# Two-stage transformer stack with gated feed-forward, mixing and attention layers

A Trainium2 kernel in raw Bass, and a series of changes to it. Each change is traced through the code, then its result is given.

Each weight panel passes through a two-slot pipeline: the scalar engine copies `raw` into `w_hi`, GpSimd subtracts to form `w_lo`, and the tensor engine multiplies with both parts in `three`, signalling `panel_done`. Activations are split into high and low parts in the same way, and each norm takes its mean square from a constant matmul, a guess from the scalar engine and one Newton step on the Vector engine. `mixer1` first runs the units of `MIX_UNITS` through PSUM banks 0 to 3, then a software-pipelined attention loop over 16 units, four per head. In that loop scores use banks 0 to 3, transposes banks 4 and 5, and head outputs and their sums banks 6 and 7. Every engine runs its own queue, and explicit semaphore counts order all sharing of buffers and banks.

## The inputs

The reference program's inputs, by name, type and shape:

~~~text
x: float32 [1, 512, 1024]
ffn1_norm: float32 [2, 1024]
ffn1_w_gate: float32 [2, 1024, 2816]
ffn1_w_up: float32 [2, 1024, 2816]
ffn1_w_down: float32 [2, 2816, 1024]
mix_norm: float32 [2, 1024]
w_in: float32 [2, 1024, 2048]
pool_w: float32 [2, 4, 64, 64]
pool_scale: float32 [2, 256]
fourier_w: float32 [2, 256, 256]
lam_q1: float32 [2, 64]
lam_k1: float32 [2, 64]
lam_q2: float32 [2, 64]
lam_k2: float32 [2, 64]
attn_head_norm: float32 [2, 512]
w_out: float32 [2, 1024, 1024]
ffn2_norm: float32 [2, 1024]
ffn2_w_gate: float32 [2, 1024, 2816]
ffn2_w_up: float32 [2, 1024, 2816]
ffn2_w_down: float32 [2, 2816, 1024]
final_norm: float32 [1024]
mem_2: float32 [1, 256, 1024]
norm_g_2: float32 [2, 1024]
w_in_2: float32 [2, 1024, 3584]
w_out_2: float32 [2, 1024, 1024]
mem_norm_g_2: float32 [2, 1024]
w_mem_kv_2: float32 [2, 1024, 512]
qk_g_2: float32 [2, 6, 64]
~~~

## The kernel

This version passes the check below. Parts that the changes do not touch are left out, as marked.

~~~python
from contextlib import ExitStack
import math
import numpy as np
import concourse.bass as bass
from concourse import mybir
F32 = mybir.dt.float32
F32R = mybir.dt.float32r
ALU = mybir.AluOpType
ACT = mybir.ActivationFunctionType
AX_X = mybir.AxisListType.X
P = 128
D = 1024
T = 512
KB = D // P
TB = T // P
LAYERS = 2
FF = 2816
FB = FF // P
PANEL = 2048
EPS = 1e-6
MASKED = -1e30
UP_PANELS = FB
DOWN_PANELS = FB // 2
FFN_PANELS = UP_PANELS + DOWN_PANELS
MIX_PANELS = 12
OUT_PANELS = 4
LAYER1_PANELS = 2 * FFN_PANELS + MIX_PANELS + OUT_PANELS
GROUPS = 8
LAYER2_PANELS = 2 * GROUPS + OUT_PANELS
BASE2 = LAYERS * LAYER1_PANELS
ALL_PANELS = BASE2 + LAYERS * LAYER2_PANELS
SPARE_PANELS = 2
DOWN_ORDER = [4, 5, 6, 7, 0, 1, 2, 3]
DONE_ORDER = [0, 1, 4, 5, 6, 7, 2, 3]
SUM_BANK = 4
HEADS1 = 4
UNITS1 = HEADS1 * TB
SLOPES = [2.0 ** (-8.0 * (i + 1) / HEADS1) for i in range(HEADS1)]
PAD = 8
WINDOWS = (2, 4, 8, 16)
TOE = 2 * T - P
G_FFN1, G_MIX, G_FFN2, G_POOL, G_HEAD, G_KEEP, G_LAM, NV1 = 0, 8, 16, 24, 26, 30, 31, 32
G_NORM, G_MEM, G_QK, NV2 = 0, 8, 16, 32
C_ID, C_MEAN, C_HALF, C_HEAD, C_ROT = range(5)
NC = 5 * P + 1
MIX_ORDER = (
# ... lines 47 to 56 left out
MIX_UNITS = [(kind, c, i % 4, ends) for i, (kind, c, ends) in enumerate(MIX_ORDER)]
NORMED = "afqkv"
NU = len(MIX_UNITS)
NORMED_BEFORE = [sum(u[0] in NORMED for u in MIX_UNITS[:i]) for i in range(NU + 1)]
READY_BEFORE = [sum(u[3] is None for u in MIX_UNITS[:i]) for i in range(NU + 1)]
READY1 = READY_BEFORE[NU]
UNITS2 = 64
PAIR_UNITS = 2 * TB
# ... lines 65 to 75 left out
LAG_TR = 3
LAG_OUT = 4
LAG_GATE = 5
def lagged(here, before, s, lag):
    i = s - lag
    if i < 0:
        return (before, before.n + i) if before else None
    return (here, i) if here and i < here.n else None
def run_stages(l, fori, step, producer):
    def stage(here, before, produce):
        for s in range(here.n if here else LAG_GATE + 1):
            step(here, before, s, produce)
# ... lines 88 to 142 left out
def build(nc, x, mem, stream, vecs1, vecs2, final_g, lamv, consts, dist, masks, recip, rope, out):
    ctx = ExitStack()
    with ctx:
        def sb(name, shape, dt=F32, stack=ctx):
            return stack.enter_context(nc.sbuf_tensor(name, shape, dt))
        def sem(name):
            return ctx.enter_context(nc.semaphore(name))
# ... lines 150 to 175 left out
        def const(i):
            return cst[:, i * P:(i + 1) * P]
# ... lines 178 to 226 left out
        ps = ctx.enter_context(nc.psum_tensor("ps", [P, 8, 512], F32))
# ... lines 228 to 295 left out
        def slot(ap, p):
            return ap[:, p % 2, :]
# ... lines 298 to 313 left out
        def _(gp):
            with gp.Fori(0, (ALL_PANELS + SPARE_PANELS) // 2) as i:
                for s in range(2):
                    gp.wait_ge(hi_split, 2 * i + s + 1)
                    gp.tensor_tensor(w_lo[:, s, :], raw[:, s, :], w_hi[:, s, :].bitcast(F32),
                                     ALU.subtract).then_inc(lo_split, 1)
        @block.tensor
        def _(pe):
            def three(dst, l_hi, l_lo, r_hi, r_lo, first, last):
                pe.matmul(dst, l_hi, r_hi, start=first, stop=False)
                pe.matmul(dst, l_hi, r_lo, start=False, stop=False)
                return pe.matmul(dst, l_lo, r_hi, start=False, stop=last)
            def sum_squares(n):
                pe.wait_ge(x_ready, 8 * n + DONE_ORDER.index(SUM_BANK) + 1)
                for i in range(KB):
                    add_square(n, i)
            def panel(p):
                pe.wait_ge(lo_split, p + 1)
            def add_square(n, i):
                pe.wait_ge(square_ready, 8 * n + i + 1)
                pe.matmul(ps[:, SUM_BANK, :], const(C_MEAN), sq[:, i % 2, :],
                          start=(i == 0), stop=(i == KB - 1)).then_inc(sum_step, 1)
# ... lines 336 to 352 left out
            def up(p, c, s):
                panel(p)
                w = [t[:, s, :].rearrange("p (k g n) -> p k g n", k=KB, g=2) for t in (w_hi, w_lo)]
                for k in range(KB):
                    for g in range(2):
                        mm = three(ps[:, 2 * (c % 2) + g, :], w[0][:, k, g, :], w[1][:, k, g, :],
                                   h_hi[:, k, :], h_lo[:, k, :], k == 0, k == KB - 1)
                mm.then_inc(panel_done, 1)
            def down(p, d, s, F, first=False, last=False):
# ... lines 362 to 375 left out
                mm.then_inc(panel_done, 1)
            def feed_forward(n, F, p0, odd):
                first_panel(n, p0, odd)
                up(p0 + 1, 1, 1 - odd)
                with pe.Fori(1, FB // 2) as i:
                    for c in range(2):
                        pe.wait_ge(gate_up_out, FB * F + 2 * i + c - 1)
                        up(p0 + 2 * i + c, c, (odd + c) % 2)
                pd = p0 + UP_PANELS
                pe.wait_ge(hid_ready, FB * F + 2)
                down(pd, 0, odd % 2, F, first=True)
                with pe.Fori(0, (DOWN_PANELS - 3) // 2) as i:
                    for e in range(2):
                        down(pd + 1 + 2 * i + e, 1 + 2 * i + e, (odd + 1 + e) % 2, F)
                for d in (DOWN_PANELS - 2, DOWN_PANELS - 1):
                    down(pd + d, d, (odd + d) % 2, F, last=(d == DOWN_PANELS - 1))
            def project_out(p0, odd, ready):
                for j in range(OUT_PANELS):
                    panel(p0 + j)
                    w = [t[:, (odd + j) % 2, :].rearrange("p (k g n) -> p k g n", k=KB, g=2) for t in (w_hi, w_lo)]
                    for g in range(2):
                        for k in range(KB):
                            if j == 0 and g == 0:
                                ready(k)
                            mm = three(ps[:, DONE_ORDER[2 * j + g], :], w[0][:, k, g, :], w[1][:, k, g, :],
                                       h_hi[:, k, :], h_lo[:, k, :], k == 0, k == KB - 1)
                        if g == 0:
                            mm.then_inc(out_ready, 1)
                    mm.then_inc(panel_done, 1)
            def mixer1(l, n, p0):
                lo0 = NU * l
                def finish(i, mm):
                    mm.then_inc(unit_ready if MIX_UNITS[i][3] is None else panel_done, 1)
                def free_bank(i):
                    pe.wait_ge(unit_lo, lo0 + i - 3)
                def feature_major(i, j):
                    panel(p0 + j)
# ... lines 413 to 442 left out
                for e in range(2):
# ... lines 444 to 452 left out
                    if e == 0:
                        mm.then_inc(panel_done, 1)
                i += 2
                for j in (9, 10):
# ... lines 457 to 475 left out
                for c in range(2):
                    free_bank(i)
                    pe.wait_ge(pooled, 2 * l + c + 1)
                    s = slice(512 + P * c, 512 + P * c + P)
                    mm = three(ps[:, MIX_UNITS[i][2], :], w_hi[:, 0, s], w_lo[:, 0, s],
                               m_hi[:, c, :], m_lo[:, c, :], True, True)
                    finish(i, mm)
                    i += 1
                pe.wait_ge(unit_lo, lo0 + NU)
                u0 = UNITS1 * l
                for s in range(UNITS1 + 6):
                    if s < UNITS1:
                        h, b = units1[s]
                        if s >= 2:
                            pe.wait_ge(s_max, u0 + s - 1)
                        for j in range(2):
                            r, c = slice(64 * j, 64 * j + 64), slice(P * b, P * b + P)
                            mm = three(ps[:, 2 * (s % 2) + j, :], q_hi[r, h, c], q_lo[r, h, c],
                                       k_hi[r, h, :], k_lo[r, h, :], True, True)
                        mm.then_inc(s_scores, 1)
                    if 3 <= s <= UNITS1 + 2:
                        u = s - 3
                        pe.wait_ge(s_att, u0 + u + 1)
                        if u >= 2:
                            pe.wait_ge(s_tlo, u0 + u - 1)
                        for kb in range(TB):
                            mm = pe.transpose(ps[:, 4 + u % 2, P * kb:P * kb + P],
                                              att1[:, u % 2, P * kb:P * kb + P], const(C_ID))
                        mm.then_inc(s_tr, 1)
                    if s >= 4 and (s - 4) % TB == TB - 1 and s - 4 < UNITS1:
                        h = (s - 4) // TB
                        pe.wait_ge(s_tlo, u0 + s - 3)
                        if h:
                            pe.wait_ge(s_oguess, HEADS1 * l + h)
                        for kb in range(TB):
                            c = slice(P * h, P * h + P)
                            mm = three(ps[:, 6 + h % 2, :], v_hi[:, kb, c], v_lo[:, kb, c],
                                       at_hi[:, kb, :], at_lo[:, kb, :], kb == 0, kb == TB - 1)
                        mm.then_inc(s_o, 1)
                    if s >= 5 and (s - 5) % TB == TB - 1 and s - 5 < UNITS1:
                        h = (s - 5) // TB
                        pe.wait_ge(s_osq, HEADS1 * l + h + 1)
                        if h:
                            pe.wait_ge(s_y, HEADS1 * l + h)
                        pe.matmul(ps[:, 7 - h % 2, :], const(C_HEAD), sq[:, 0, :],
                                  start=True, stop=True).then_inc(s_osum, 1)
                project_out(p0 + MIX_PANELS, 1,
                            lambda k: pe.wait_ge(s_y, HEADS1 * l + k - 3) if k >= 4 else None)
            def chunk_slices(s):
                return [t[:, s, :].rearrange("p (k g n) -> p k g n", k=KB, g=2) for t in (w_hi, w_lo)]
            def mem_group(G, p, act_hi, act_lo, width, busy):
                w_ = slice(0, width)
                for c in range(4):
                    busy[c]()
                    if c % 2 == 0:
                        panel(p + c // 2)
                    w = chunk_slices(c // 2)
                    for k in range(KB):
                        mm = three(ps[:, c, w_], w[0][:, k, c % 2, :], w[1][:, k, c % 2, :],
                                   act_hi[:, k, :], act_lo[:, k, :], k == 0, k == KB - 1)
                    mm.then_inc(panel_done if c % 2 else chunk_ready, 1)
                    if 1 <= c <= 2:
                        j = c - 1
                        pe.wait_ge(hn_in, 2 * G + j + 1)
                        pe.matmul(ps[:, 5 + 2 * j, w_], const(C_HALF), sq[:, j, w_],
                                  start=True, stop=True).then_inc(hn_mm, 1)
            def scores(stage, u):
                h, b = u // TB, u % TB
                r, c, w = slice(64 * (h % 2), 64 * (h % 2) + 64), slice(P * b, P * b + P), slice(0, stage.widths[u])
                if stage.memory:
                    k_split = km_hi[r, h // 2, w], km_lo[r, h // 2, w]
                else:
                    k_split = qk_hi[r, 1, w], qk_lo[r, 1, w]
                return three(ps[:, u % 2, w], qk_hi[r, h // 2, c], qk_lo[r, h // 2, c], *k_split, True, True)
# ... lines 550 to 599 left out
            def producer(l, gi, beside):
                G = GROUPS * l + gi
                p = BASE2 + LAYER2_PANELS * l + 2 * gi
                rot0 = 12 * l + 2 * (gi - 2)
                def rotate(j):
                    pe.matmul(ps[:, 6, :], const(C_ROT), xs[:, j, :], start=True, stop=True)
                    pe.matmul(ps[:, 7, :], const(C_HALF), sq[:, j, :], start=True, stop=True).then_inc(hn_mm, 1)
                def step(s):
                    if s > 7:
                        return
                    c = s // 2
                    if s == 0:
                        pe.wait_ge(v_in, 7 * l + gi - 1)
                    if s == 2:
                        pe.wait_ge(hn_in, 2 * G + 1)
                        pe.wait_ge(g_in, 7 * l + gi - 1)
                        rotate(0)
                    if s == 4:
                        pe.wait_ge(hn_in, 2 * G + 2)
                        pe.wait_ge(hn_ms, 2 * G + 1)
                        pe.wait_ge(hn_rot, rot0 + 1)
                        rotate(1)
                    if s == 6:
                        pe.wait_ge(hn_ms, 2 * G + 2)
                    if s % 4 == 0:
                        panel(p + s // 4)
                    w = chunk_slices(c // 2)
                    for k in range(4 * (s % 2), 4 * (s % 2) + 4):
                        mm = three(ps[:, 4 if c < 3 else 7, :], w[0][:, k, c % 2, :], w[1][:, k, c % 2, :],
                                   h_hi[:, k, :], h_lo[:, k, :], k == 0, k == KB - 1)
                    if s % 2:
                        mm.then_inc(panel_done if c % 2 else chunk_ready, 1)
                return step
            def stack2(l):
# ... lines 634 to 656 left out
            pe.matmul(ps[:, 7, 0:4], newt[0:64, 0, 0:P], hraw[0:64, 0, 0:4],
                      start=True, stop=True).then_inc(lam_mm, 1)
            with pe.Fori(0, LAYERS) as l:
                p0 = LAYER1_PANELS * l
# ... lines 661 to 672 left out
        def _(act):
            def split(p, s):
                act.wait_ge(raw_ready[s], 8 * (p - s) + 16)
                act.activation(w_hi[:, s, :], raw[:, s, :], ACT.Copy).then_inc(hi_split, 1)
            def split_after(p, s):
                act.wait_ge(panel_done, p + 1)
                split(p + 2, s)
            def guesses(src, width, done):
                w = slice(0, width)
                act.activation(guess[:, 0, w], src, ACT.Abs_reciprocal_sqrt, bias=eps)
                act.activation(ms[:, 0, w], src, ACT.Identity, bias=eps)
                act.drain()
                act.activation(newt[:, 0, w], guess[:, 0, w], ACT.Square).then_inc(done, 1)
            def pair_guesses(width):
                w = slice(0, width)
                act.activation(guess[:, :, w], ms[:, :, w], ACT.Abs_reciprocal_sqrt)
                act.drain()
                act.activation(newt[:, :, w], guess[:, :, w], ACT.Square).then_inc(hn_guess, 1)
            def norm(n):
                for i, m in enumerate(DONE_ORDER):
                    act.wait_ge(x_ready, 8 * n + i + 1)
                    if i >= 2:
                        act.wait_ge(sum_step, 8 * n + i - 1)
                    act.activation(sq[:, i % 2, :], x_sb[:, m, :], ACT.Square).then_inc(square_ready, 1)
                act.wait_ge(sum_step, 8 * n + 8)
                guesses(ps[:, SUM_BANK, :], T, guess_ready)
            def gained(n, last_panel, odd, h_free):
                gain = G_FFN1 if n[1] == 0 else G_MIX if n[1] == 1 else G_FFN2
                n = n[0]
                def square(i):
                    if i >= 2:
                        act.wait_ge(sum_step, 8 * n + i - 1)
                    act.activation(sq[:, i % 2, :], x_sb[:, DONE_ORDER[i], :], ACT.Square).then_inc(square_ready, 1)
                for i, m in enumerate(DONE_ORDER):
                    act.wait_ge(x_ready, 8 * n + i + 1)
                    if h_free and i < 2:
                        square(i)
                    if h_free and i == 2:
                        act.wait_ge(panel_done, last_panel + 1)
                    if h_free and i == 2:
                        for m2 in DONE_ORDER[:2]:
                            act.activation(h_hi[:, m2, :], x_sb[:, m2, :], ACT.Copy,
                                           scale=v1[:, gain + m2:gain + m2 + 1]).then_inc(h_hi_ready, 1)
                    if i >= 2 or not h_free:
                        act.activation(h_hi[:, m, :], x_sb[:, m, :], ACT.Copy,
                                       scale=v1[:, gain + m:gain + m + 1]).then_inc(h_hi_ready, 1)
                    if not h_free and i < 2:
                        square(i)
                if last_panel is not None:
                    split_after(last_panel, odd)
                for i in range(2, KB):
                    square(i)
                act.wait_ge(sum_step, 8 * n + KB)
                guesses(ps[:, SUM_BANK, :], T, guess_ready)
            def feed_forward(F, p0, odd):
                with act.Fori(0, FB // 2) as i:
                    for e in range(2):
                        act.wait_ge(gate_in, FB * F + 2 * i + e + 1)
                        act.activation(hraw[:, e, :], hraw[:, e, :], ACT.Silu).then_inc(silu_ready, 1)
                        act.wait_ge(panel_done, p0 + 2 * i + e + 1)
                        split(p0 + 2 * i + e + 2, (odd + e) % 2)
                pd = p0 + UP_PANELS
                with act.Fori(0, (DOWN_PANELS - 1) // 2) as i:
                    for e in range(2):
                        split_after(pd + 2 * i + e, (odd + e) % 2)
            def mixer1(l, p0):
                act.dma_start(dist_sb[:], dist).then_inc(in_mix, 16)
                act.dma_start(rec_sb[:].rearrange("p a n -> p (a n)"), recip).then_inc(in_mix, 16)
                for i, (kind, c, bank, ends) in enumerate(MIX_UNITS):
                    if kind == "yf" and c == 0:
                        split_after(p0 + 7, 0)
                    if kind in NORMED:
                        act.wait_ge(unit_in, NORMED_BEFORE[NU] * l + NORMED_BEFORE[i + 1])
                    elif ends is None:
                        act.wait_ge(unit_ready, READY1 * l + READY_BEFORE[i + 1])
                    else:
                        act.wait_ge(panel_done, p0 + ends + 1)
                    src, scale = hraw[:, i % 2, :] if kind in NORMED else ps[:, bank, :], 1.0
                    if kind == "a":
                        dst = apad[:, c, PAD:PAD + T]
                    elif kind in ("f", "yf"):
# ... lines 754 to 758 left out
                    elif kind == "v":
                        dst, src = v_hi[:, c % 4, 256 * (c // 4):256 * (c // 4) + 256], src[:, 0:256]
                    elif kind == "fc":
                        dst = fc_hi[:, c, :]
                    elif kind == "four":
                        dst = h_hi[:, 2 + c, :]
                    else:
                        dst, scale = h_hi[:, c, :], v1[:, G_POOL + c:G_POOL + c + 1]
                    act.activation(dst, src, ACT.Copy, scale=scale).then_inc(unit_hi, 1)
                    if ends is not None and (kind, c) != ("a", 0):
                        act.wait_ge(panel_done, p0 + ends + 1)
                        split(p0 + ends + 2, (ends + 1) % 2)
                def head_bias(h):
                    if h >= 2:
                        act.wait_ge(s_max, UNITS1 * l + TB * (h - 1))
                    act.activation(bias[:, h % 2, :], dist_sb[:], ACT.Copy, scale=-SLOPES[h]).then_inc(bias_ready, 1)
                u0 = UNITS1 * l
                act.wait_ge(in_mix, 32 * l + 32)
                head_bias(0)
                act.wait_ge(unit_lo, NU * l + NU)
                for s in range(UNITS1 + 7):
                    if s < UNITS1:
                        act.wait_ge(s_max, u0 + s + 1)
                        for j in range(2):
                            ins = act.activation(prob1[:, s % 2, j, :], prob1[:, s % 2, j, :], ACT.Exp,
                                                 bias=nmx[:, s % 2, j:j + 1], accum_out=ssum[:, s % 2, j:j + 1])
                        ins.then_inc(s_exp, 1)
                        if s % TB == 0 and s // TB + 1 < HEADS1:
                            head_bias(s // TB + 1)
                    if 3 <= s <= UNITS1 + 2:
                        u = s - 3
                        h, b = units1[u]
                        act.wait_ge(s_tr, u0 + u + 1)
                        if b == 0 and h:
                            act.wait_ge(s_o, HEADS1 * l + h)
                        act.activation(at_hi[:, :, P * b:P * b + P],
                                       ps[:, 4 + u % 2, :].rearrange("p (k n) -> p k n", k=TB),
                                       ACT.Copy).then_inc(s_thi, 1)
                    if s >= 5 and (s - 5) % TB == TB - 1 and s - 5 < UNITS1:
                        h = (s - 5) // TB
                        act.wait_ge(s_o, HEADS1 * l + h + 1)
                        act.activation(sq[:, 0, :], ps[:, 6 + h % 2, :], ACT.Square).then_inc(s_osq, 1)
                    if s >= 6 and (s - 6) % TB == TB - 1 and s - 6 < UNITS1:
                        h = (s - 6) // TB
                        act.wait_ge(s_osum, HEADS1 * l + h + 1)
                        guesses(ps[:, 7 - h % 2, :], T, s_oguess)
                for j in range(OUT_PANELS - 1):
                    split_after(p0 + MIX_PANELS + j, (j + 1) % 2)
            def head_norm_in(j, bank, width, gain):
                w = slice(0, width)
                if isinstance(gain, int):
                    g = v2[:, gain:gain + 1]
                else:
                    g = v2[:, bass.ds(gain, 1)]
                act.activation(xs[:, j, w], ps[:, bank, w], ACT.Copy, scale=g)
                act.activation(sq[:, j, w], ps[:, bank, w], ACT.Square).then_inc(hn_in, 1)
            def mean_square(i, j, bank, width):
                w = slice(0, width)
                act.wait_ge(hn_mm, i + 1)
                act.activation(ms[:, j, w], ps[:, bank, w], ACT.Identity, bias=eps).then_inc(hn_ms, 1)
            def attention_step(here, before, s, produce):
# ... lines 820 to 836 left out
                if here and not here.memory and s == 5:
                    act.wait_ge(v_tr, 7 * here.l + here.gi)
                    for h in range(2):
                        ins = act.activation(
                            vp_hi[:, :, h, 64 * h:64 * h + 64],
                            ps[:, 5, :].rearrange("p (t n) -> p t n", t=TB)[:, :, 64 * h:64 * h + 64], ACT.Copy)
                    ins.then_inc(v_thi, 1)
                if produce and s == 7:
                    produce.gates()
            def producer(l, gi, beside):
                G = GROUPS * l + gi
                p = BASE2 + LAYER2_PANELS * l + 2 * gi
                def step(s):
                    if s == 2:
                        act.wait_ge(chunk_ready, 2 * G + 1)
                        act.wait_ge(hn_out, G)
                        head_norm_in(0, 4, T, G_QK + 2 * gi)
                    if s == 3:
                        mean_square(2 * G, 0, 7, T)
                    if s == 4:
                        act.wait_ge(panel_done, p + 1)
                        head_norm_in(1, 4, T, G_QK + 2 * gi + 1)
                        split(p + 2, 0)
                    if s == 5:
                        mean_square(2 * G + 1, 1, 7, T)
                        act.drain()
                        pair_guesses(T)
                    if s == 6:
                        act.wait_ge(chunk_ready, 2 * G + 2)
                        act.activation(hraw[:, 0, :], ps[:, 4, :], ACT.Copy).then_inc(v_in, 1)
                def gates():
                    act.wait_ge(panel_done, p + 2)
                    if isinstance(gi, int):
                        dst = y[:, gi - 2, :]
                    else:
                        dst = y[:, bass.ds(gi - 2, 1), :]
                    act.activation(dst, ps[:, 7, :], ACT.Silu).then_inc(g_in, 1)
                    split(p + 3, 1)
                step.gates = gates
                return step
            def stack2(l):
# ... lines 878 to 881 left out
                head_norm_in(0, 0, 256, G_QK)
                act.wait_ge(panel_done, p0 + 1)
                head_norm_in(1, 1, 256, G_QK + 1)
                split(p0 + 2, 0)
# ... lines 886 to 891 left out
                act.activation(hraw[:, 0, 0:256], ps[:, 2, 0:256], ACT.Copy)
                act.wait_ge(panel_done, p0 + 2)
                act.activation(hraw[:, 1, 0:256], ps[:, 3, 0:256], ACT.Copy).then_inc(v_in, 1)
                split(p0 + 3, 1)
                act.wait_ge(v_tr, 7 * l + 1)
                for h in range(2):
                    ins = act.activation(
                        vm_hi[:, :, :, h, 64 * h:64 * h + 64],
                        ps[:, 4, :].rearrange("p (t c n) -> p t c n", t=2, c=2)[:, :, :, 64 * h:64 * h + 64], ACT.Copy)
                ins.then_inc(v_thi, 1)
                act.wait_ge(chunk_ready, 2 * g0 + 3)
                act.wait_ge(hn_out, g0 + 1)
                head_norm_in(0, 0, T, G_QK + 2)
                act.wait_ge(panel_done, p0 + 3)
                head_norm_in(1, 1, T, G_QK + 3)
                split(p0 + 4, 0)
# ... lines 908 to 912 left out
                act.activation(y[:, 6, :], ps[:, 2, :], ACT.Silu)
                act.wait_ge(panel_done, p0 + 4)
                act.activation(y[:, 7, :], ps[:, 3, :], ACT.Silu).then_inc(g_in, 1)
                split(p0 + 5, 1)
# ... lines 917 to 920 left out
            for dst, src in ((cst, consts), (v1_all, vecs1), (v2_all, vecs2), (fin_g, final_g)):
                act.dma_start(dst[:], src).then_inc(in_small, 16)
            act.dma_start(hraw[0:64, 1, 0:8], lamv).then_inc(in_small, 16)
            for s in range(2):
                split(s, s)
            act.wait_ge(lam_mm, 1)
            act.activation(hraw[:, 1, 8:12], ps[:, 7, 0:4], ACT.Exp).then_inc(lam_exp, 1)
            with act.Fori(0, LAYERS) as l:
                p0 = LAYER1_PANELS * l
# ... lines 930 to 942 left out
            for i in range(KB):
                if i >= 2:
                    act.wait_ge(mem_sum, i - 1)
                act.activation(sq[:, i % 2, 0:256], memn[:, i, :], ACT.Square).then_inc(mem_sq, 1)
            act.wait_ge(mem_sum, KB)
            act.wait_ge(x_ready, 8 * (3 * LAYERS + 2))
# ... lines 949 to 953 left out
        def _(dve):
            rstd = guess[:, 0, :]
            def newton(width, slots=1):
                at = (slice(None), slice(0, slots), slice(0, width))
                dve.tensor_tensor(newt[at], ms[at], newt[at], ALU.mult)
                dve.drain()
                dve.tensor_scalar(newt[at], newt[at], -0.5, 1.5, ALU.mult, ALU.add)
                dve.drain()
                dve.tensor_tensor(guess[at], newt[at], guess[at], ALU.mult)
                dve.drain()
            def remainder(dst, src, hi):
                return dve.tensor_tensor(dst, src, hi.bitcast(F32), ALU.subtract)
            def norm(n, gain):
# ... lines 967 to 969 left out
                def whole(k):
                    dve.scalar_tensor_tensor(out=wholes[k % 3], in0=x_sb[:, k, :], scalar=gain[:, k:k + 1],
                                             in1=rstd, op0=ALU.mult, op1=ALU.mult)
# ... lines 973 to 980 left out
            def low(n, i, gain):
                m = DONE_ORDER[i]
                dve.wait_ge(h_hi_ready, 8 * n + i + 1)
                dve.scalar_tensor_tensor(out=h_lo[:, m, :], in0=x_sb[:, m, :], scalar=gain[:, m:m + 1],
                                         in1=h_hi[:, m, :].bitcast(F32), op0=ALU.mult,
                                         op1=ALU.subtract).then_inc(h_ready, 1)
            def update(done, scale, n=None, gain=None, lag=1):
                for i in range(KB + lag):
                    if i < KB:
                        m = DONE_ORDER[i]
                        dve.wait_ge(*done(i))
                        dve.scalar_tensor_tensor(out=x_sb[:, m, :], in0=ps[:, m, :], scalar=scale, in1=x_sb[:, m, :],
                                                 op0=ALU.mult, op1=ALU.add).then_inc(x_ready, 1)
                    if n is not None and 0 <= i - lag < KB:
                        low(n, i - lag, gain)
            def feed_forward(n, F, p0, o0, next_n, next_gain):
                dve.wait_ge(guess_ready, n + 1)
                newton(T)
                with dve.Fori(0, FB // 2) as i:
                    for e in range(2):
                        dve.wait_ge(panel_done, p0 + 2 * i + e + 1)
                        c = bass.ds(2 * i + e, 1)
                        dve.tensor_tensor(hraw[:, e, :], ps[:, 2 * e, :], rstd, ALU.mult).then_inc(gate_in, 1)
                        dve.tensor_tensor(sq[:, e, :], ps[:, 2 * e + 1, :], rstd, ALU.mult).then_inc(gate_up_out, 1)
                        dve.drain()
                        dve.wait_ge(silu_ready, FB * F + 2 * i + e + 1)
                        dve.tensor_tensor(sq[:, e, :], hraw[:, e, :], sq[:, e, :], ALU.mult)
                        dve.drain()
                        dve.tensor_copy(hid_hi[:, c, :], sq[:, e:e + 1, :])
                        dve.drain()
                        remainder(hid_lo[:, c, :], sq[:, e:e + 1, :], hid_hi[:, c, :]).then_inc(hid_ready, 1)
                update(lambda i: (panel_done, p0 + FFN_PANELS) if i == KB - 1 else (out_ready, o0 + i + 1),
                       0.5, next_n, next_gain)
            def project_out(p0, o0, next_n=None, next_gain=None):
                update(lambda i: (panel_done, p0 + i // 2 + 1) if i % 2 else (out_ready, o0 + i // 2 + 1),
                       1.0, next_n, next_gain, KB)
            def pool_block(l, c):
                n = T + 2 * PAD
                up = slice(64, P)
                a = apad[:, c, :]
                w0, w1 = win[:, 0, :], win[:, 1, :]
                dve.tensor_tensor(w0[:, 1:n], a[:, 0:n - 1], a[:, 1:n], ALU.add)
                dve.drain()
                if c == 0:
                    dve.tensor_tensor(w1[up, 2:n - 1], w0[up, 1:n - 2], w0[up, 3:n], ALU.add)
                else:
                    dve.tensor_tensor(w1[:, 2:n - 1], w0[:, 1:n - 2], w0[:, 3:n], ALU.add)
                    dve.drain()
                    dve.tensor_tensor(w0[:, 4:n - 3], w1[:, 2:n - 5], w1[:, 6:n - 1], ALU.add)
                    dve.drain()
                    dve.tensor_tensor(w1[up, 8:n - 7], w0[up, 4:n - 11], w0[up, 12:n - 3], ALU.add)
                dve.drain()
                t = slice(PAD, PAD + T)
                if c == 0:
                    dve.wait_ge(in_mix, 32 * l + 32)
                for rows, w in ((slice(0, 64), w0), (up, w1)):
                    dve.tensor_tensor(hraw[rows, c, :], w[rows, t], rec_sb[rows, c, :], ALU.mult)
                dve.drain()
                dve.tensor_tensor(hraw[:, c, :], hraw[:, c, :], a[:, t], ALU.subtract)
                dve.drain()
                dve.tensor_copy(m_hi[:, c, :], hraw[:, c, :])
                dve.drain()
                remainder(m_lo[:, c, :], hraw[:, c, :], m_hi[:, c, :]).then_inc(pooled, 1)
            def mixer1(l, n, p0):
                dve.wait_ge(guess_ready, n + 1)
                newton(T)
                dve.engine_nop().then_inc(rstd_ready, 1)
                dve.memset(apad[:, :, 0:PAD], 0.0)
                dve.memset(apad[:, :, PAD + T:], 0.0)
                dve.drain()
                for i, (kind, c, bank, ends) in enumerate(MIX_UNITS):
                    src = ps[:, bank, :]
                    if (kind, c) in (("q", 2), ("k", 1)):
                        pool_block(l, int(kind == "k"))
                        dve.drain()
                    if (kind, c) == ("q", 0):
                        dve.wait_ge(rstd_turned, l + 1)
                        dve.tensor_copy(tok_rstd[:], ps[:, SUM_BANK, :].rearrange("p (t n) -> p t n", t=TB)[:, :, 0])
                    if kind in NORMED:
                        if ends is None:
                            dve.wait_ge(unit_ready, READY1 * l + READY_BEFORE[i + 1])
                        else:
                            dve.wait_ge(panel_done, p0 + ends + 1)
                        normed = hraw[:, i % 2, :]
                        if kind == "v":
                            ins = dve.tensor_scalar(normed[:, 0:256], src[:, 0:256], tok_rstd[:, c % 4:c % 4 + 1],
                                                    None, ALU.mult)
                        else:
                            ins = dve.scalar_tensor_tensor(out=normed, in0=src, scalar=0.125 if kind == "q" else 1.0,
                                                           in1=rstd, op0=ALU.mult, op1=ALU.mult)
                        ins.then_inc(unit_in, 1)
                        dve.drain()
                        src = normed
                    dve.wait_ge(unit_hi, NU * l + i + 1)
                    if kind == "a":
                        dve.memset(tick[:], 0.0).then_inc(unit_lo, 1)
                        continue
                    if kind in ("f", "yf"):
                        ins = remainder(f_lo[:, c, :], src, f_hi[:, c, :])
                    elif kind == "q":
                        ins = remainder(q_lo[:, c, :], src, q_hi[:, c, :])
                    elif kind == "k":
                        ins = remainder(k_lo[:, c, :], src, k_hi[:, c, :])
                    elif kind == "v":
                        s = slice(256 * (c // 4), 256 * (c // 4) + 256)
                        ins = remainder(v_lo[:, c % 4, s], src[:, 0:256], v_hi[:, c % 4, s])
                    elif kind == "fc":
# ... lines 1088 to 1090 left out
                    else:
                        ins = dve.scalar_tensor_tensor(out=h_lo[:, c, :], in0=src,
                                                       scalar=v1[:, G_POOL + c:G_POOL + c + 1],
                                                       in1=h_hi[:, c, :].bitcast(F32), op0=ALU.mult, op1=ALU.subtract)
                    ins.then_inc(unit_lo, 1)
                u0 = UNITS1 * l
                for s in range(UNITS1 + 8):
                    if s < UNITS1:
                        h, b = units1[s]
                        dve.wait_ge(s_scores, u0 + s + 1)
                        if b == 0:
                            dve.wait_ge(bias_ready, HEADS1 * l + h + 1)
                        if s >= 2:
                            dve.wait_ge(s_att, u0 + s - 1)
# ... lines 1105 to 1111 left out
                    if 1 <= s <= UNITS1:
# ... lines 1113 to 1121 left out
                        dve.scalar_tensor_tensor(out=att1[:, u % 2, :], in0=prob1[:, u % 2, 1, :],
                                                 scalar=rsum[:, u % 2, 1:2], in1=att1[:, u % 2, :],
                                                 op0=ALU.mult, op1=ALU.add).then_inc(s_att, 1)
                    if 3 <= s <= UNITS1 + 2:
                        u = s - 3
                        q = slice(P * units1[u][1], P * units1[u][1] + P)
                        dve.wait_ge(s_thi, u0 + u + 1)
                        remainder(at_lo[:, :, q], ps[:, 4 + u % 2, :].rearrange("p (k n) -> p k n", k=TB),
                                  at_hi[:, :, q]).then_inc(s_tlo, 1)
                    if s >= 7 and (s - 7) % TB == TB - 1 and s - 7 < UNITS1:
                        h = (s - 7) // TB
                        dve.wait_ge(s_oguess, HEADS1 * l + h + 1)
                        newton(T)
                        dve.scalar_tensor_tensor(out=hraw[:, 0, :], in0=ps[:, 6 + h % 2, :], scalar=v1[:, G_HEAD + h:G_HEAD + h + 1],
                                                 in1=rstd, op0=ALU.mult, op1=ALU.mult)
                        dve.drain()
                        dve.tensor_copy(h_hi[:, 4 + h, :], hraw[:, 0, :])
                        dve.drain()
                        remainder(h_lo[:, 4 + h, :], hraw[:, 0, :], h_hi[:, 4 + h, :]).then_inc(s_y, 1)
                project_out(p0 + MIX_PANELS, 18 * l + KB - 1, n + 1, v1[:, G_FFN2:G_FFN2 + KB])
            def head_norm(G, width, scales):
                dve.wait_ge(hn_guess, G + 1)
                newton(width, 2)
                w = slice(0, width)
                for j in range(2):
                    dve.scalar_tensor_tensor(out=xs[:, j, w], in0=xs[:, j, w], scalar=scales[j], in1=guess[:, j, w],
                                             op0=ALU.mult, op1=ALU.mult)
                dve.drain()
            def head_split(width, dst_hi, dst_lo):
                w = slice(0, width)
                dve.tensor_copy(dst_hi[:, :, w], xs[:, :, w])
                dve.drain()
                remainder(dst_lo[:, :, w], xs[:, :, w], dst_hi[:, :, w]).then_inc(hn_out, 1)
            def attention_step(here, before, s, produce):
# ... lines 1156 to 1198 left out
                if here and not here.memory and s == 5:
                    dve.wait_ge(v_thi, 7 * here.l + here.gi)
                    for h in range(2):
                        c = slice(64 * h, 64 * h + 64)
                        ins = remainder(vp_lo[:, :, h, c], ps[:, 5, :].rearrange("p (t n) -> p t n", t=TB)[:, :, c],
                                        vp_hi[:, :, h, c])
                    ins.then_inc(v_tlo, 1)
                if produce:
                    produce(s)
            def producer(l, gi, beside):
                G = GROUPS * l + gi
                def step(s):
                    if s in (3, 5):
                        j = (s - 3) // 2
                        dve.wait_ge(hn_mm, 2 * G + j + 1)
                        dve.tensor_tensor(xs[:, j, :], xs[:, j, :], rope_sb[:, 0, :], ALU.mult)
                        dve.tensor_tensor(hraw[:, 1, :], ps[:, 6, :], rope_sb[:, 1, :], ALU.mult)
                        dve.drain()
                        dve.tensor_tensor(xs[:, j, :], xs[:, j, :], hraw[:, 1, :], ALU.add).then_inc(hn_rot, 1)
                    if s == 6:
                        head_norm(G, T, (0.125, 1.0))
                    if s == beside.n - 1:
                        dve.wait_ge(t_scores, beside.u0 + beside.n)
                        head_split(T, qk_hi, qk_lo)
# ... lines 1223 to 1302 left out
def blocks(w, cols):
    r, n = w.shape
    return w.reshape(r // P, P, n // cols, cols).transpose(2, 1, 0, 3).reshape(n // cols, P, -1)
# ... lines 1306 to 1308 left out
    def put(panels):
        nonlocal at
        out[at:at + len(panels), :, :panels.shape[2]] = panels
        at += len(panels)
    def feed_forward(gate, up, down):
        both = np.stack([gate.reshape(D, FB, P), up.reshape(D, FB, P)], 2).reshape(D, 2 * FF)
        put(blocks(both, 2 * P))
        put(down.reshape(DOWN_PANELS, 2, P, D).transpose(0, 2, 1, 3).reshape(DOWN_PANELS, P, PANEL))
    def out_blocks(w):
        put(blocks(w.reshape(D, KB, P)[:, DONE_ORDER].reshape(D, D), 2 * P))
# ... lines 1319 to 1345 left out
def columns(v):
    return v.reshape(-1, P).T
def kernel(**inputs):
# ... lines 1349 to 1373 left out
    args = [nc.dram_tensor(f"in_{k}", a.shape, mybir.dt.from_np(a.dtype), kind="ExternalInput").ap()
            for k, a in arrays.items()]
    args.append(nc.dram_tensor("out_x", (P, KB, T), F32, kind="ExternalOutput").ap())
# ... lines 1377 to 1382 left out
~~~

## The check

Each version is built for the chip and then run in the instruction-level simulator with its race detector on. The run must end, and the outputs must be finite and agree with the reference within bounds. A version can fail by a data race (a PSUM bank conflict among them), a semaphore race, a deadlock, NaN or inf, wrong values, a read of memory that it has not written, or a refusal by the build. The simulator fills memory that was never written with NaN and refuses most reads of bytes that still belong to an earlier tile.

## Change 1, to the kernel above

~~~diff
--- before.py
+++ after.py
@@ -506,19 +506,16 @@
                         h = (s - 4) // TB
                         pe.wait_ge(s_tlo, u0 + s - 3)
                         if h:
-                            pe.wait_ge(s_oguess, HEADS1 * l + h)
+                            pe.wait_ge(s_y, HEADS1 * l + h)
                         for kb in range(TB):
                             c = slice(P * h, P * h + P)
-                            mm = three(ps[:, 6 + h % 2, :], v_hi[:, kb, c], v_lo[:, kb, c],
+                            mm = three(ps[:, 6, :], v_hi[:, kb, c], v_lo[:, kb, c],
                                        at_hi[:, kb, :], at_lo[:, kb, :], kb == 0, kb == TB - 1)
                         mm.then_inc(s_o, 1)
                     if s >= 5 and (s - 5) % TB == TB - 1 and s - 5 < UNITS1:
                         h = (s - 5) // TB
                         pe.wait_ge(s_osq, HEADS1 * l + h + 1)
-                        if h:
-                            pe.wait_ge(s_y, HEADS1 * l + h)
-                        pe.matmul(ps[:, 7 - h % 2, :], const(C_HEAD), sq[:, 0, :],
-                                  start=True, stop=True).then_inc(s_osum, 1)
+                        pe.matmul(ps[:, 7, :], const(C_HEAD), sq[:, 0, :], start=True, stop=True).then_inc(s_osum, 1)
                 project_out(p0 + MIX_PANELS, 1,
                             lambda k: pe.wait_ge(s_y, HEADS1 * l + k - 3) if k >= 4 else None)
             def chunk_slices(s):
@@ -797,11 +794,11 @@
                     if s >= 5 and (s - 5) % TB == TB - 1 and s - 5 < UNITS1:
                         h = (s - 5) // TB
                         act.wait_ge(s_o, HEADS1 * l + h + 1)
-                        act.activation(sq[:, 0, :], ps[:, 6 + h % 2, :], ACT.Square).then_inc(s_osq, 1)
+                        act.activation(sq[:, 0, :], ps[:, 6, :], ACT.Square).then_inc(s_osq, 1)
                     if s >= 6 and (s - 6) % TB == TB - 1 and s - 6 < UNITS1:
                         h = (s - 6) // TB
                         act.wait_ge(s_osum, HEADS1 * l + h + 1)
-                        guesses(ps[:, 7 - h % 2, :], T, s_oguess)
+                        guesses(ps[:, 7, :], T, s_oguess)
                 for j in range(OUT_PANELS - 1):
                     split_after(p0 + MIX_PANELS + j, (j + 1) % 2)
             def head_norm_in(j, bank, width, gain):
@@ -1050,9 +1047,6 @@
                 dve.drain()
                 for i, (kind, c, bank, ends) in enumerate(MIX_UNITS):
                     src = ps[:, bank, :]
-                    if (kind, c) in (("q", 2), ("k", 1)):
-                        pool_block(l, int(kind == "k"))
-                        dve.drain()
                     if (kind, c) == ("q", 0):
                         dve.wait_ge(rstd_turned, l + 1)
                         dve.tensor_copy(tok_rstd[:], ps[:, SUM_BANK, :].rearrange("p (t n) -> p t n", t=TB)[:, :, 0])
@@ -1073,8 +1067,10 @@
                         src = normed
                     dve.wait_ge(unit_hi, NU * l + i + 1)
                     if kind == "a":
-                        dve.memset(tick[:], 0.0).then_inc(unit_lo, 1)
+                        dve.engine_nop().then_inc(unit_lo, 1)
                         continue
+                    if (kind, c) in (("q", 2), ("k", 1)):
+                        pool_block(l, int(kind == "k"))
                     if kind in ("f", "yf"):
                         ins = remainder(f_lo[:, c, :], src, f_hi[:, c, :])
                     elif kind == "q":
@@ -1132,7 +1128,7 @@
                         h = (s - 7) // TB
                         dve.wait_ge(s_oguess, HEADS1 * l + h + 1)
                         newton(T)
-                        dve.scalar_tensor_tensor(out=hraw[:, 0, :], in0=ps[:, 6 + h % 2, :], scalar=v1[:, G_HEAD + h:G_HEAD + h + 1],
+                        dve.scalar_tensor_tensor(out=hraw[:, 0, :], in0=ps[:, 6, :], scalar=v1[:, G_HEAD + h:G_HEAD + h + 1],
                                                  in1=rstd, op0=ALU.mult, op1=ALU.mult)
                         dve.drain()
                         dve.tensor_copy(h_hi[:, 4 + h, :], hraw[:, 0, :])
~~~

The change fixes head outputs in bank 6 and their sums in bank 7 behind an `s_y` wait, calls `pool_block` after the `unit_hi` wait, and signals `"a"` units by `engine_nop`. Two things are to be checked: whether the `s_y` wait covers every reader of both banks without a wait cycle, and whether `hraw[:, i % 2, :]` still holds the unit when `remainder` reads it after `pool_block`.

`s_y` is incremented by the `remainder` that ends a head on the Vector engine, behind drains that follow the `scalar_tensor_tensor` reading `ps[:, 6, :]`. That work begins after `dve.wait_ge(s_oguess, HEADS1 * l + h + 1)`, which `guesses` signals after both its reads of `ps[:, 7, :]`. For h = 1 the tensor engine waits at s = 11 for the increment of Vector step 10, which is fed by tensor steps up to 10. Both banks are covered and no circle forms.

A feature-major panel has 256 columns, two 128-wide blocks, so its units come in pairs, and `v` units come in fours. `("q", 2)` opens a pair and has even `i`; `("k", 1)` closes one and has odd `i`. Their `normed` slots are `hraw` 0 and 1. `pool_block(l, int(kind == "k"))` writes `hraw[rows, c, :]` with c = 0 and 1, the same slots, after `normed` was copied to `q_hi` or `k_hi`.

`remainder(q_lo[:, c, :], src, q_hi[:, c, :])` then subtracts from pooled data, so the high and low parts of that query block sum to the pooled block. The same happens to `k` block 1. The scores of heads 2 and 1 are wrong.

Verdict: it gives wrong values.

Result: the version gave wrong values.

~~~text
output 0 (1, 512, 1024): relative error 1.322e+00 (under 2e-2 is asked for); farthest at (0, 255, 979): 86.69966125488281 for -115.28306579589844
~~~

## Change 2, to the kernel above

~~~diff
--- before.py
+++ after.py
@@ -506,10 +506,10 @@
                         h = (s - 4) // TB
                         pe.wait_ge(s_tlo, u0 + s - 3)
                         if h:
-                            pe.wait_ge(s_oguess, HEADS1 * l + h)
+                            pe.wait_ge(s_y, HEADS1 * l + h)
                         for kb in range(TB):
                             c = slice(P * h, P * h + P)
-                            mm = three(ps[:, 6 + h % 2, :], v_hi[:, kb, c], v_lo[:, kb, c],
+                            mm = three(ps[:, 6, :], v_hi[:, kb, c], v_lo[:, kb, c],
                                        at_hi[:, kb, :], at_lo[:, kb, :], kb == 0, kb == TB - 1)
                         mm.then_inc(s_o, 1)
                     if s >= 5 and (s - 5) % TB == TB - 1 and s - 5 < UNITS1:
~~~

The change makes the tensor engine write every head's output to `ps[:, 6, :]` and wait on `s_y` instead of `s_oguess` before the next head. Two things are to be checked: whether `ACT.Square` and the final `scalar_tensor_tensor` read the bank just written for every `h`, and whether the `C_HEAD` sum in `ps[:, 7 - h % 2, :]` leaves that output intact until its last read.

The tensor engine now calls `three(ps[:, 6, :], ...)` for h = 0, 1, 2 and 3. The scalar engine still squares `ps[:, 6 + h % 2, :]`, and the Vector engine's final `scalar_tensor_tensor` still reads `ps[:, 6 + h % 2, :]`: bank 6 for even heads, bank 7 for odd ones. In this loop only the `C_HEAD` matmul of an even head now writes bank 7. At h = 1 that bank holds head 0's sum, and `ACT.Square` squares that sum instead of head 1's output.

The `C_HEAD` matmul goes to `ps[:, 7 - h % 2, :]` with `start=True`. For h = 1 that is bank 6, where head 1's output lies. The output is overwritten before any engine has read it, and the Vector engine then scales head 0's sum from bank 7 as if it were the head.

The chain `s_o`, `s_osq`, `s_osum`, `s_oguess`, `s_y` still orders every access, so nothing races. Heads 1 and 3 put wrong blocks into `h_hi[:, 4 + h, :]`, and `project_out` carries them into `x_sb`.

Verdict: it gives wrong values.

Result: the version gave wrong values.

~~~text
output 0 (1, 512, 1024): relative error 1.337e+00 (under 2e-2 is asked for); farthest at (0, 155, 1013): -103.20474243164062 for 88.81173706054688
~~~

## Change 3, to the kernel above

~~~diff
--- before.py
+++ after.py
@@ -727,10 +727,9 @@
             def feed_forward(F, p0, odd):
                 with act.Fori(0, FB // 2) as i:
                     for e in range(2):
+                        split_after(p0 + 2 * i + e, (odd + e) % 2)
                         act.wait_ge(gate_in, FB * F + 2 * i + e + 1)
                         act.activation(hraw[:, e, :], hraw[:, e, :], ACT.Silu).then_inc(silu_ready, 1)
-                        act.wait_ge(panel_done, p0 + 2 * i + e + 1)
-                        split(p0 + 2 * i + e + 2, (odd + e) % 2)
                 pd = p0 + UP_PANELS
                 with act.Fori(0, (DOWN_PANELS - 1) // 2) as i:
                     for e in range(2):
@@ -741,6 +740,8 @@
                 for i, (kind, c, bank, ends) in enumerate(MIX_UNITS):
                     if kind == "yf" and c == 0:
                         split_after(p0 + 7, 0)
+                    if ends is not None and (kind, c) not in (("a", 1), ("pool", 1)):
+                        split_after(p0 + ends, (ends + 1) % 2)
                     if kind in NORMED:
                         act.wait_ge(unit_in, NORMED_BEFORE[NU] * l + NORMED_BEFORE[i + 1])
                     elif ends is None:
@@ -776,7 +777,7 @@
                 act.wait_ge(in_mix, 32 * l + 32)
                 head_bias(0)
                 act.wait_ge(unit_lo, NU * l + NU)
-                for s in range(UNITS1 + 7):
+                for s in range(UNITS1 + 6):
                     if s < UNITS1:
                         act.wait_ge(s_max, u0 + s + 1)
                         for j in range(2):
@@ -785,8 +786,8 @@
                         ins.then_inc(s_exp, 1)
                         if s % TB == 0 and s // TB + 1 < HEADS1:
                             head_bias(s // TB + 1)
-                    if 3 <= s <= UNITS1 + 2:
-                        u = s - 3
+                    if 2 <= s <= UNITS1 + 1:
+                        u = s - 2
                         h, b = units1[u]
                         act.wait_ge(s_tr, u0 + u + 1)
                         if b == 0 and h:
~~~

The change moves a panel split ahead of the Silu and adds splits ahead of the mixer units on the scalar engine, and moves its `at_hi` copy one step earlier in a loop one step shorter. Two things are to be checked: whether `mixer1` splits each panel exactly once, keeping `hi_split` in step with the panels, and whether the earlier `s_tr` wait forms no cycle with the tensor engine's `s_osq` wait.

For a unit with `ends` set, the new `split_after(p0 + ends, (ends + 1) % 2)` runs `split(p0 + ends + 2, ...)`. The old block under `if ends is not None and (kind, c) != ("a", 0):` is kept and runs the same split after the unit's copy. Outside `"a"` and `("pool", 1)` each such unit splits its panel twice. The two `"a"` units share one 256-column panel; one splits early, the other late, which is also twice.

The first split of panel p raises `hi_split`, and GpSimd starts `gp.tensor_tensor(w_lo[:, s, :], raw[:, s, :], w_hi[:, s, :].bitcast(F32), ...)`. The second split waits only for `panel_done` at p - 1 and for `raw_ready[s]`, both already met. Only `lo_split` reports the GpSimd read, so `w_hi[:, s, :]` is rewritten while it may be read. `hi_split` also runs ahead of the panels.

The attention loop holds a second fault. At s = 8 the scalar engine waits for `s_tr` at u0 + 7 before its Square; the tensor engine stands at u0 + 6 waiting for that Square's `s_osq`. The unit loop comes earlier, so the race is met first.

Verdict: it fails with a data race.

Result: the version failed with a data race.

~~~text
RaceCondition: Single-core race (core 0)
WRITE(w_hi) without proper synchronization with prior op READ(w_hi) which is Pool instruction #58, but this WRITE is only synchronized with Pool instructions through #55.
Prior Instruction I-112 :  PL TensorTensor wait:S[hi_split]>=R[Pool_tmp_109] out=[dt.float32r@w_lo_set+2048:[[4096, 128], [1, 2048]]] in=[dt.float32@raw_set+2048:[[4096, 128], [1, 2048]], dt.float32@w_hi_set+2048:[[4096, 128], [1, 2048]]] op=AluOpType.subtract  update:S[lo_split]++1
Current Instruction I-4625 : ACT Activation wait:S[raw_ready1]>=R[Activation_tmp_4587] out=[dt.float32r@w_hi_set+2048:[[4096, 128], [1, 2048]]] in=[dt.float32@raw_set+2048:[[4096, 128], [1, 2048]], 0, 1, 0] func=ActivationFunctionType.Copy  update:S[hi_split]++1
~~~

## Change 4, to the kernel above

~~~diff
--- before.py
+++ after.py
@@ -506,19 +506,16 @@
                         h = (s - 4) // TB
                         pe.wait_ge(s_tlo, u0 + s - 3)
                         if h:
-                            pe.wait_ge(s_oguess, HEADS1 * l + h)
+                            pe.wait_ge(s_y, HEADS1 * l + h)
                         for kb in range(TB):
                             c = slice(P * h, P * h + P)
-                            mm = three(ps[:, 6 + h % 2, :], v_hi[:, kb, c], v_lo[:, kb, c],
+                            mm = three(ps[:, 6, :], v_hi[:, kb, c], v_lo[:, kb, c],
                                        at_hi[:, kb, :], at_lo[:, kb, :], kb == 0, kb == TB - 1)
                         mm.then_inc(s_o, 1)
                     if s >= 5 and (s - 5) % TB == TB - 1 and s - 5 < UNITS1:
                         h = (s - 5) // TB
                         pe.wait_ge(s_osq, HEADS1 * l + h + 1)
-                        if h:
-                            pe.wait_ge(s_y, HEADS1 * l + h)
-                        pe.matmul(ps[:, 7 - h % 2, :], const(C_HEAD), sq[:, 0, :],
-                                  start=True, stop=True).then_inc(s_osum, 1)
+                        pe.matmul(ps[:, 7, :], const(C_HEAD), sq[:, 0, :], start=True, stop=True).then_inc(s_osum, 1)
                 project_out(p0 + MIX_PANELS, 1,
                             lambda k: pe.wait_ge(s_y, HEADS1 * l + k - 3) if k >= 4 else None)
             def chunk_slices(s):
@@ -797,11 +794,11 @@
                     if s >= 5 and (s - 5) % TB == TB - 1 and s - 5 < UNITS1:
                         h = (s - 5) // TB
                         act.wait_ge(s_o, HEADS1 * l + h + 1)
-                        act.activation(sq[:, 0, :], ps[:, 6 + h % 2, :], ACT.Square).then_inc(s_osq, 1)
+                        act.activation(sq[:, 0, :], ps[:, 6, :], ACT.Square).then_inc(s_osq, 1)
                     if s >= 6 and (s - 6) % TB == TB - 1 and s - 6 < UNITS1:
                         h = (s - 6) // TB
                         act.wait_ge(s_osum, HEADS1 * l + h + 1)
-                        guesses(ps[:, 7 - h % 2, :], T, s_oguess)
+                        guesses(ps[:, 7, :], T, s_oguess)
                 for j in range(OUT_PANELS - 1):
                     split_after(p0 + MIX_PANELS + j, (j + 1) % 2)
             def head_norm_in(j, bank, width, gain):
@@ -1132,7 +1129,7 @@
                         h = (s - 7) // TB
                         dve.wait_ge(s_oguess, HEADS1 * l + h + 1)
                         newton(T)
-                        dve.scalar_tensor_tensor(out=hraw[:, 0, :], in0=ps[:, 6 + h % 2, :], scalar=v1[:, G_HEAD + h:G_HEAD + h + 1],
+                        dve.scalar_tensor_tensor(out=hraw[:, 0, :], in0=ps[:, 6, :], scalar=v1[:, G_HEAD + h:G_HEAD + h + 1],
                                                  in1=rstd, op0=ALU.mult, op1=ALU.mult)
                         dve.drain()
                         dve.tensor_copy(h_hi[:, 4 + h, :], hraw[:, 0, :])
~~~

The change keeps every head's output in bank 6 and its sum in bank 7, and makes the tensor engine wait on `s_y` before the next head's output. Two things are to be checked: whether bank 7, now without a wait of its own, has been read by `guesses` before the next sum overwrites it, and whether the `s_y` wait is always reachable and covers bank 6's last read.

`guesses(ps[:, 7, :], T, s_oguess)` reads bank 7 twice, drains, and then signals. The Vector engine passes `dve.wait_ge(s_oguess, HEADS1 * l + h + 1)` before it works on head h and raises `s_y` at the end. The tensor engine waits for `s_y` at `HEADS1 * l + h` at s = 4h + 7, one step before the `C_HEAD` matmul of head h on the same queue. When that matmul overwrites bank 7, `guesses` of head h - 1 has finished.

Bank 6 has two readers per head. `ACT.Square` raises `s_osq`, which the tensor engine awaits before the sum, and so precedes `s_oguess` and `s_y`. The `scalar_tensor_tensor` is followed by a drain, the copy, another drain and the `remainder` that raises `s_y`. Both reads precede the next output.

The awaited increment is made at Vector step 4h + 6. It needs `s_thi` of unit 4h + 3, transposed at tensor step 4h + 6, and the guess that follows the sum of tensor step 4h + 4. Both precede the wait, so it is reached. `project_out` starts bank 6 or 7 only after `s_y` reaches `HEADS1 * l + 4`.

Verdict: it passes the check.

Result: the version passed the check.

## Change 5, to the kernel above

~~~diff
--- before.py
+++ after.py
@@ -801,7 +801,7 @@
                     if s >= 6 and (s - 6) % TB == TB - 1 and s - 6 < UNITS1:
                         h = (s - 6) // TB
                         act.wait_ge(s_osum, HEADS1 * l + h + 1)
-                        guesses(ps[:, 7 - h % 2, :], T, s_oguess)
+                        guesses(ps[:, 7, :], T, s_oguess)
                 for j in range(OUT_PANELS - 1):
                     split_after(p0 + MIX_PANELS + j, (j + 1) % 2)
             def head_norm_in(j, bank, width, gain):
~~~

The change makes `guesses` in the first mixer's attention read `ps[:, 7, :]` for every head instead of `ps[:, 7 - h % 2, :]`. Two things are to be checked: whether the `C_HEAD` matmul puts its sum in bank 7 for odd `h` as well as even, and whether the `s_osum` wait orders this read after the last write to bank 7.

The tensor engine issues `pe.matmul(ps[:, 7 - h % 2, :], const(C_HEAD), sq[:, 0, :], ...)`, which puts the sums of heads 0, 1, 2, 3 in banks 7, 6, 7, 6. The outputs go to `ps[:, 6 + h % 2, :]`, banks 6, 7, 6, 7. For h = 1 and h = 3, then, bank 7 holds the head's own output o, and the sum in bank 6 is read by nobody.

On those heads `guesses` stores o + eps in `ms` and the inverse root of its magnitude in `guess`. `newton` multiplies by 1.5 - 0.5 * ms * guess², which is 1 where o + eps is positive and 2 where it is negative. `rstd` becomes a per-element factor of the output in place of a head's inverse root mean square.

The output matmuls precede the `C_HEAD` matmul on the queue, and the Trainium skill's TensorE page says matmuls complete in program order, so `s_osum` follows the last write of bank 7. The next write there, head 2's sum, waits on `s_y`. The read is ordered, but `h_hi[:, 5, :]` and `h_hi[:, 7, :]` receive wrongly scaled heads.

Verdict: it gives wrong values.

Result: the version gave wrong values.

~~~text
output 0 (1, 512, 1024): relative error 1.165e+00 (under 2e-2 is asked for); farthest at (0, 295, 312): 80.29039764404297 for -112.43992614746094
~~~

## Change 6, to the kernel above

~~~diff
--- before.py
+++ after.py
@@ -727,10 +727,9 @@
             def feed_forward(F, p0, odd):
                 with act.Fori(0, FB // 2) as i:
                     for e in range(2):
+                        split_after(p0 + 2 * i + e, (odd + e) % 2)
                         act.wait_ge(gate_in, FB * F + 2 * i + e + 1)
                         act.activation(hraw[:, e, :], hraw[:, e, :], ACT.Silu).then_inc(silu_ready, 1)
-                        act.wait_ge(panel_done, p0 + 2 * i + e + 1)
-                        split(p0 + 2 * i + e + 2, (odd + e) % 2)
                 pd = p0 + UP_PANELS
                 with act.Fori(0, (DOWN_PANELS - 1) // 2) as i:
                     for e in range(2):
@@ -741,6 +740,8 @@
                 for i, (kind, c, bank, ends) in enumerate(MIX_UNITS):
                     if kind == "yf" and c == 0:
                         split_after(p0 + 7, 0)
+                    if ends is not None and (kind, c) not in (("a", 1), ("pool", 1)):
+                        split_after(p0 + ends, (ends + 1) % 2)
                     if kind in NORMED:
                         act.wait_ge(unit_in, NORMED_BEFORE[NU] * l + NORMED_BEFORE[i + 1])
                     elif ends is None:
@@ -765,9 +766,8 @@
                     else:
                         dst, scale = h_hi[:, c, :], v1[:, G_POOL + c:G_POOL + c + 1]
                     act.activation(dst, src, ACT.Copy, scale=scale).then_inc(unit_hi, 1)
-                    if ends is not None and (kind, c) != ("a", 0):
-                        act.wait_ge(panel_done, p0 + ends + 1)
-                        split(p0 + ends + 2, (ends + 1) % 2)
+                    if (kind, c) == ("pool", 1):
+                        split_after(p0 + ends, (ends + 1) % 2)
                 def head_bias(h):
                     if h >= 2:
                         act.wait_ge(s_max, UNITS1 * l + TB * (h - 1))
~~~

The change moves the scalar engine's panel splits ahead of the Silu in `feed_forward` and ahead of the mixer units, keeping the one after `("pool", 1)`. Two things are to be checked: whether each panel is still split exactly once and in order under the new `("a", 1)` and `("pool", 1)` conditions, and whether no `panel_done` wait now precedes work on which that panel depends.

In `feed_forward`, `split_after(p0 + 2 * i + e, (odd + e) % 2)` expands to the wait and the `split` of the two removed lines, so each pass of the inner loop still splits one panel. In `mixer1` the kernel split at every unit with `ends` except `("a", 0)`; now it does so at every one except `("a", 1)`, with `("pool", 1)` still handled after its copy. A panel has 256 columns, two 128-wide blocks, so the two `"a"` units share one panel and one of them splits it. Every other moved split crosses only its own unit's copy, which keeps the panels in order.

The Silu waits on `gate_in`, which the Vector engine raises after `dve.wait_ge(panel_done, p0 + 2 * i + e + 1)`. A normed unit with `ends` waits on `unit_in`, raised after `dve.wait_ge(panel_done, p0 + ends + 1)`; any other such unit waits for that count directly.

Each moved wait was therefore already a condition of the work it now precedes, so the awaited panel does not depend on that work. At that count the tensor engine has passed `lo_split` for the panel, so GpSimd has finished with the `raw` and `w_hi` slot.

Verdict: it passes the check.

Result: the version passed the check.

## Change 7, to the kernel above

~~~diff
--- before.py
+++ after.py
@@ -483,7 +483,7 @@
                     i += 1
                 pe.wait_ge(unit_lo, lo0 + NU)
                 u0 = UNITS1 * l
-                for s in range(UNITS1 + 6):
+                for s in range(UNITS1 + 5):
                     if s < UNITS1:
                         h, b = units1[s]
                         if s >= 2:
@@ -493,8 +493,8 @@
                             mm = three(ps[:, 2 * (s % 2) + j, :], q_hi[r, h, c], q_lo[r, h, c],
                                        k_hi[r, h, :], k_lo[r, h, :], True, True)
                         mm.then_inc(s_scores, 1)
-                    if 3 <= s <= UNITS1 + 2:
-                        u = s - 3
+                    if 2 <= s <= UNITS1 + 1:
+                        u = s - 2
                         pe.wait_ge(s_att, u0 + u + 1)
                         if u >= 2:
                             pe.wait_ge(s_tlo, u0 + u - 1)
~~~

The change issues the tensor engine's attention transposes one step earlier and shortens its loop by one step. Two things are to be checked: whether the `s_att` and `s_tlo` waits at the new position can be met without a cycle and still protect `ps[:, 4 + u % 2, :]`, and whether the shortened loop still reaches the last head's `C_HEAD` matmul.

Transposes of unit u now stand at tensor step u + 2. Their `s_att` wait needs the exponentials of unit u, scalar step u, and its scores, tensor step u. Their wait `pe.wait_ge(s_tlo, u0 + u - 1)` counts units 0 to u - 2, and unit u - 2 is the previous user of `ps[:, 4 + u % 2, :]`. Its `remainder` follows `s_thi`, so the scalar copy and the Vector read have both ended.

That `remainder` belongs to Vector step u + 1 and needs the scalar copy of step u + 1, whose transposes were issued at tensor step u. The tight case is the first unit of head h ≥ 1, u' = 4h: its copy at scalar step 4h + 3 also waits for `s_o` at `HEADS1 * l + h`. The tensor engine signals that at its own step 4h + 3, and the transposes that need unit 4h's `s_tlo` come at step 4h + 4. No circle forms.

The `C_HEAD` matmul of head h is issued when s - 5 = 4h + 3, so at s = 8, 12, 16 and 20. `range(UNITS1 + 5)` runs s from 0 to 20 and reaches the last one; the transposes end at s = 17.

Verdict: it passes the check.

Result: the version passed the check.

## Change 8, on top of change 6

~~~diff
--- before.py
+++ after.py
@@ -794,14 +794,14 @@
                         act.activation(at_hi[:, :, P * b:P * b + P],
                                        ps[:, 4 + u % 2, :].rearrange("p (k n) -> p k n", k=TB),
                                        ACT.Copy).then_inc(s_thi, 1)
+                    if s >= 4 and (s - 4) % TB == TB - 1 and s - 4 < UNITS1:
+                        h = (s - 4) // TB
+                        act.wait_ge(s_o, HEADS1 * l + h + 1)
+                        act.activation(sq[:, 0, :], ps[:, 6, :], ACT.Square).then_inc(s_osq, 1)
                     if s >= 5 and (s - 5) % TB == TB - 1 and s - 5 < UNITS1:
                         h = (s - 5) // TB
-                        act.wait_ge(s_o, HEADS1 * l + h + 1)
-                        act.activation(sq[:, 0, :], ps[:, 6 + h % 2, :], ACT.Square).then_inc(s_osq, 1)
-                    if s >= 6 and (s - 6) % TB == TB - 1 and s - 6 < UNITS1:
-                        h = (s - 6) // TB
                         act.wait_ge(s_osum, HEADS1 * l + h + 1)
-                        guesses(ps[:, 7 - h % 2, :], T, s_oguess)
+                        guesses(ps[:, 7, :], T, s_oguess)
                 for j in range(OUT_PANELS - 1):
                     split_after(p0 + MIX_PANELS + j, (j + 1) % 2)
             def head_norm_in(j, bank, width, gain):
@@ -1018,8 +1018,13 @@
                 n = T + 2 * PAD
                 up = slice(64, P)
                 a = apad[:, c, :]
+                def step(dst, src, d, rows=slice(0, P), lo=0):
+                    ins = dve.tensor_tensor(dst[rows, lo + d:n - d], src[rows, lo:n - 2 * d], src[rows, lo + 2 * d:n],
+                                            ALU.add)
+                    dve.drain()
+                    return ins
                 w0, w1 = win[:, 0, :], win[:, 1, :]
-                dve.tensor_tensor(w0[:, 1:n], a[:, 0:n - 1], a[:, 1:n], ALU.add)
+                dve.tensor_tensor(w0[:, 1:n], a[:, 0:n - 1], a[:, 1:n], ALU.add).then_inc(unit_lo, 1)
                 dve.drain()
                 if c == 0:
                     dve.tensor_tensor(w1[up, 2:n - 1], w0[up, 1:n - 2], w0[up, 3:n], ALU.add)
~~~

The change moves the scalar engine's head square and guess one step earlier with fixed banks 6 and 7, and adds an unused `step` helper and a `unit_lo` increment to `pool_block`. Two things are to be checked: whether banks 6 and 7 are where the tensor engine puts each head's output and sum, and whether `unit_lo` still counts finished units exactly for its waiters.

In the version it starts from, the tensor engine writes outputs to `ps[:, 6 + h % 2, :]` and sums to `ps[:, 7 - h % 2, :]`. The scalar engine now squares bank 6 and guesses from bank 7 for every h. Heads 0 and 2 fit; for heads 1 and 3 the two banks are swapped, which would give wrong heads. This stands in the attention loop, which the tensor, scalar and Vector engines enter after the unit loop.

`free_bank(i)` waits for `unit_lo` at `lo0 + i - 3`, that is, until units 0 to i - 4 are finished; unit i - 4 was the last user of bank `i % 4`. Let `("q", 2)` have index m. When `pool_block` starts, the Vector engine has made m increments. The new `.then_inc(unit_lo, 1)` makes the count `lo0 + m + 1`, exactly what unit m + 4 awaits.

Unit m + 4 uses bank `m % 4`, where `("q", 2)` still lies. The Vector engine reads it in the unit's `scalar_tensor_tensor` only after the rest of `pool_block`. Nothing orders the tensor write against that read, and the Trainium skill's PSUM page says the hardware does not arbitrate such a collision. This fault is met first.

Verdict: it fails with a data race.

Result: the version failed with a data race.

~~~text
PsumBankConflict: PSUM bank conflict (core 0): PE WRITE(ps) and the earlier DVE READ(ps) both use PSUM bank 2, partitions 0-31, and nothing orders them: the earlier instruction is DVE instruction #180 and engine PE is only synchronized with DVE instructions through #173. Two engines may not access one 2048-byte PSUM bank within the same 32-partition quadrant at the same time, reads included and whether or not their bytes overlap (here partitions 0-127 on DVE and 0-127 on PE): the bank is one single-ported RAM per partition and the hardware does not arbitrate. On trn2 the NEFF runs to completion and NRT reports TRAINIUM_NC_ERROR_TYPE_PSUM_COLLISION (NRT_EXEC_COMPLETED_WITH_ERR, code 1004), a colliding read can return corrupted data and a colliding Activation or DVE write is mostly dropped; measured for every pairing of a PE write, an Activation read or write and a DVE read or write in one block, clean across quadrants and across banks. Order the two with a semaphore wait, or put them on different banks. (neuron-cc's scheduler fences such pairs, in a pass concourse does not run; Tile serializes the accesses to each PSUM bank.)
[cut]
~~~
